# A change to a kernel

A Trainium2 kernel in Tile for eight cores. Each change is traced through the code before it is run; then its result is given, and at the end why.

## The inputs

From the reference program:

~~~python
D_MODEL = 1024
BATCH = 1
SEQ = 1024
DEPTH = 2
GRID_W = 64
CTX_LEN = 256
N_MIXERS = 2
MIXER_MLA = 0
MIXER_CONV = 1
N_A = (DEPTH + 1) // 2
N_B = DEPTH // 2
MLA_HEADS = 8
Q_LORA = 384
KV_LORA = 128
NOPE_DIM = 128
ROPE_DIM = 64
V_DIM = 128
QK_DIM = NOPE_DIM + ROPE_DIM
ROPE_THETA = 10000.0
Q_BLOCK = 128
CONV_WIDTH = 31
FFN_DIM = 2816
FFN_CONV_WIDTH = 3
EPS = 1e-6
kernel_name = "hybrid_mla_conformer_dit_block"
_drawn_inputs = setup_float32
def setup_float32(seed: int = 0) -> dict:
    key = jax.random.key(0)
    ks = iter(jax.random.split(key, 40))
    f32 = jnp.float32
    D = D_MODEL
    def nrm(shape, scale):
        return jax.random.normal(next(ks), shape, f32) * scale
    def gain(shape):
        return 1.0 + nrm(shape, 0.05)
    return {
        "x": nrm((BATCH, SEQ, D), 1.0),
        "c": nrm((BATCH, D), 1.0),
        "ctx": nrm((BATCH, CTX_LEN, D), 1.0),
        "c_ctx": nrm((D,), 1.0),
        "w_mod": nrm((DEPTH, D, 6 * D), 0.5 * D ** -0.5),
        "b_mod": nrm((DEPTH, 6 * D), 0.01),
        "g_pre_mix": gain((DEPTH, D)),
        "g_post_mix": gain((DEPTH, D)),
        "g_pre_ffn": gain((DEPTH, D)),
        "g_post_ffn": gain((DEPTH, D)),
        "mla_w_dqkv": nrm((N_A, D, Q_LORA + KV_LORA + ROPE_DIM), D ** -0.5),
        "mla_g_q": gain((N_A, Q_LORA)),
        "mla_w_uq": nrm((N_A, Q_LORA, MLA_HEADS * QK_DIM), Q_LORA ** -0.5),
        "mla_g_kv": gain((N_A, KV_LORA)),
        "mla_w_ukv": nrm((N_A, KV_LORA, MLA_HEADS * (NOPE_DIM + V_DIM)), KV_LORA ** -0.5),
        "mla_w_o": nrm((N_A, MLA_HEADS * V_DIM, D), (MLA_HEADS * V_DIM) ** -0.5),
        "cv_w_pw1": nrm((N_B, D, 2 * D), D ** -0.5),
        "cv_b_pw1": nrm((N_B, 2 * D), 0.01),
        "cv_w_dw": nrm((N_B, CONV_WIDTH, D), CONV_WIDTH ** -0.5),
        "cv_b_dw": nrm((N_B, D), 0.01),
        "cv_g_ln": gain((N_B, D)),
        "cv_b_ln": nrm((N_B, D), 0.01),
        "cv_w_pw2": nrm((N_B, D, D), D ** -0.5),
        "cv_b_pw2": nrm((N_B, D), 0.01),
        "ffn_w_up": nrm((DEPTH, D, 2 * FFN_DIM), D ** -0.5),
        "ffn_w_dw": nrm((DEPTH, FFN_CONV_WIDTH, 2 * FFN_DIM), FFN_CONV_WIDTH ** -0.5),
        "ffn_b_dw": nrm((DEPTH, 2 * FFN_DIM), 0.01),
        "ffn_w_down": nrm((DEPTH, FFN_DIM, D), FFN_DIM ** -0.5),
    }
def setup_float32(seed=0):
    import zlib
    import numpy as np
    out = dict(_drawn_inputs(seed))
    spreads = {}
    factors = {'g_pre_mix': 3.317,
     'g_post_mix': 2.821,
     'g_post_ffn': 2.79,
     'mla_g_q': 8.0,
     'mla_g_kv': 3.296,
     'cv_b_pw1': 30.586,
     'cv_b_dw': 22.934,
     'cv_g_ln': 3.549,
     'cv_b_ln': 38.613,
     'cv_b_pw2': 28.891,
     'ffn_b_dw': 8.0}
    for name, (base, spread) in spreads.items():
        noise = np.random.default_rng([zlib.crc32(name.encode()), seed]).standard_normal(out[name].shape)
        drawn = base * np.exp(spread * noise) if base else spread * noise
        out[name] = jnp.asarray(drawn.astype(out[name].dtype))
    for name, factor in factors.items():
        out[name] = (out[name] * factor).astype(out[name].dtype)
    return out
def setup_inputs():
    return {k: jnp.asarray(v).astype(jnp.bfloat16) for k, v in setup_float32(0).items()}
~~~

## The kernel

This version passes the check below. Parts that the changes do not touch are left out, as marked.

~~~python
import contextlib
import numpy as np
import concourse.bass as bass
import concourse.tile as tile
from concourse import mybir
F32 = mybir.dt.float32
BF = mybir.dt.bfloat16
AF = mybir.ActivationFunctionType
ALU = mybir.AluOpType
AX = mybir.AxisListType
GROUPS = [list(range(8))]
D = 1024
HALO = 2
W0 = 128 + 2 * HALO
CTXR = 32
XC = W0 + CTXR
QI = 8 * W0
NKEY = 1280
FF = 2816
FJ = 22
EPS = 1e-6
SM = float(1.0 / np.sqrt(192.0))
def input_shard_spec():
    return {"ctx": (None, ("core_a", "core_b", "hbm"), None)}
def _tables():
    n = 16
    inv = 10000.0 ** (-np.arange(n, dtype=np.float64) / n)
    pos = np.arange(1024)
    ang_r = (pos // 64)[:, None] * inv
    ang_c = (pos % 64)[:, None] * inv
    ang = np.concatenate([ang_r, ang_r, ang_c, ang_c], axis=-1)
    cos, sin = np.cos(ang), np.sin(ang)
    sign = np.where((np.arange(64) % 32) < 16, -1.0, 1.0)
    tab = np.zeros((8, 128, XC + 2), np.float32)
    for c in range(8):
        rows = (np.arange(W0) + 128 * c - HALO) % 1024
        tab[c, :64, :W0] = cos[rows].T
        tab[c, 64:, :W0] = (sin[rows] * sign).T
        tab[c, :64, W0:XC] = 1.0
        tab[c, :, XC] = 0.0 if c == 0 else 1.0
        tab[c, :, XC + 1] = 0.0 if c == 7 else 1.0
    return tab
def bc(ap, shape):
    return ap.to_broadcast(shape)
def kernel(tc, ins, outs):
    nc = tc.nc
    out = outs[0]
    act, vec, pool_e, pe, sp = nc.scalar, nc.vector, nc.gpsimd, nc.tensor, nc.sync
    tab_d = nc.inline_tensor(_tables(), name="rope_tab")
    pid_s = nc.sync.partition_id()
    pid_a = nc.scalar.partition_id()
    pid_v = nc.vector.partition_id()
    es = contextlib.ExitStack()
    with es:
        es.enter_context(tc.manual_schedule())
        wst = es.enter_context(tc.tile_pool(name="wst", bufs=7, side="right"))
        cst = es.enter_context(tc.tile_pool(name="cst", bufs=1))
        trk = es.enter_context(tc.tile_pool(name="trk", bufs=1))
        tmp = es.enter_context(tc.tile_pool(name="tmp", bufs=3))
        es_att = contextlib.ExitStack()
        att = es_att.enter_context(tc.tile_pool(name="att", bufs=1, side="right"))
        atp = es.enter_context(tc.tile_pool(name="atp", bufs=1, reuse_waits="tile"))
        def ptile(tag="P"):
            return atp.tile([128, NKEY], BF, name=tag, tag=tag, bufs=4 if tag == "P" else 2)
        def pview(shape, tag="P"):
            n = int(np.prod(shape[1:]))
            names = "abcd"[:len(shape) - 1]
            pat = "p (%s) -> p %s" % (" ".join(names), " ".join(names))
            return ptile(tag)[:, 0:n].rearrange(pat, **dict(zip(names, shape[1:])))
        esq = contextlib.ExitStack()
        qsd = esq.enter_context(tc.tile_pool(name="qsd", bufs=1))
        pools = [wst]
        cnt = [0]
        NB = [7, 3]
        def wtile():
            n = cnt[0]
            cnt[0] += 1
            if len(pools) > 1 and n % 11 >= 7:
                return pools[1].tile([128, 4096], BF, name="w2", tag="w2")
            return wst.tile([128, 4096], BF, name="w", tag="w")
        x = ins["x"]
        LNE, SIL = "natural_log_exp_and_others", "silu_and_others"
        act.preload_act_table_set(LNE)
        identf = cst.tile([128, 128], F32, name="identf")
        ones_f = qsd.tile([128, 128], F32, name="ones_f")
        pool_e.memset(ones_f[:], 1.0)
        pool_e.affine_select(out=identf[:], in_=ones_f[:], pattern=[[1, 128]], compare_op=ALU.is_equal, fill=0.0, base=0, channel_multiplier=-1)
        cc = qsd.tile([16, 128], BF, name="cc")
        sp.dma_start(out=cc[0:8, :], in_=ins["c"].rearrange("o (j p) -> (o j) p", p=128))
        sp.dma_start(out=cc[8:16, :], in_=ins["c_ctx"].rearrange("(j p) -> j p", p=128))
        xo = qsd.tile([128, D], BF, name="xo")
        xh = qsd.tile([36, D], BF, name="xh")
        sp.dma_start(out=xh[4:36, :], in_=ins["ctx"][0])
        sp.dma_start(out=xo[:], in_=x[0, bass.ds(pid_s * 128, 128), :])
        wmA = wtile()[:, 0:2048].rearrange("p (k n) -> p k n", k=8)
        sp.dma_start(out=wmA, in_=ins["w_mod"][0, :, bass.ds(pid_s * 256, 256)].rearrange("(k p) n -> p k n", p=128))
        act.dma_start(out=xh[0:2, :], in_=x[0, bass.ds(((pid_a + 7) % 8) * 128 + 126, 2), :])
        act.dma_start(out=xh[2:4, :], in_=x[0, bass.ds(((pid_a + 1) % 8) * 128, 2), :])
        v0 = qsd.tile([116, 128], BF, name="v0")
        pool_e.dma_start(out=v0[0:96, :], in_=ins["b_mod"].rearrange("l (j p) -> (l j) p", p=128))
        r0 = 96
        for nm, n in [("g_pre_mix", 16), ("mla_g_q", 3), ("mla_g_kv", 1)]:
            pool_e.dma_start(out=v0[r0:r0 + n, :], in_=ins[nm].rearrange("l (j p) -> (l j) p", p=128))
            r0 += n
        tab = cst.tile([128, XC + 2], F32, name="tab")
        sp.dma_start(out=tab[:], in_=tab_d[bass.ds(pid_s, 1), :, :].rearrange("o p c -> (o p) c"))
        wdk = qsd.tile([128, 8, 192], BF, name="wdk")
        sp.dma_start(out=wdk[:], in_=ins["mla_w_dqkv"][0, :, 384:576].rearrange("(k p) n -> p k n", p=128))
        ident = cst.tile([128, 128], BF, name="ident")
        vec.tensor_copy(out=ident[:], in_=identf[:])
        ones = cst.tile([128, 128], BF, name="ones")
        vec.memset(ones[:], 1.0)
        epsb = cst.tile([128, 1], F32, name="epsb")
        vec.memset(epsb[:], EPS)
        seed = cst.tile([128, 2], BF, name="seed")
        for i, nb in enumerate((7, 1)):
            vec.tensor_copy(out=seed[:, i:i + 1], in_=ones[:, bass.ds((pid_v + nb) % 8, 1)])
        junk = cst.tile([128, 512], BF, name="junk")
        vec.memset(junk[:], 0.0)
        dupm = qsd.tile([128, 2, 64], BF, name="dupm")
        vec.tensor_tensor(out=dupm[:, 0, :], in0=ident[:, 0:64], in1=ident[:, 64:128], op=ALU.add)
        vec.tensor_copy(out=dupm[:, 1, :], in_=dupm[:, 0, :])
        def preload(name):
            act.preload_act_table_set(name)
        es_ps = contextlib.ExitStack()
        ps = es_ps.enter_context(tc.tile_pool(name="ps0", bufs=8, space=bass.MemoryType.PSUM))
        def mmt(shape, dt=F32, p=None):
            return (p or ps).tile(shape, dt, name="mm", tag="mm")
        def warm(n, p=None):
            w = mmt([128, 512], F32, p)
            for _ in range(n):
                pe.matmul(w[:], lhsT=ones[:], rhs=junk[:], start=True, stop=True)
        cps = mmt([128, 16], BF)
        pe.transpose(cps[:], cc[:], ident[0:16, 0:16])
        cth = qsd.tile([128, 16], F32, name="cth")
        act.activation(out=cth[:], in_=cps[:], func=AF.Exp, scale=-1.0)
        vec.tensor_scalar(out=cth[:], in0=cth[:], scalar1=1.0, scalar2=None, op0=ALU.add)
        vec.reciprocal(out=cth[:], in_=cth[:])
        c32 = qsd.tile([128, 16], F32, name="c32")
        vec.tensor_tensor(out=c32[:], in0=cth[:], in1=cps[:], op=ALU.mult)
        cT = att.tile([128, 8, 4], BF, name="cT")
        c32v = c32[:].rearrange("p (a k) -> p k a", a=2)
        vec.tensor_copy(out=cT[:, :, 0:2], in_=c32v)
        vec.tensor_tensor(out=cT[:, :, 2:4], in0=c32v, in1=cT[:, :, 0:2], op=ALU.subtract)
        xT = trk.tile([128, 8, XC], F32, name="xT")
        sqx = tmp.tile([128, 8, XC], BF, name="sqx", tag="sqy", bufs=1)
        p2 = mmt([128, 8, 36], BF)
        for j in range(8):
            pe.transpose(p2[:, j, :], xh[:, 128 * j:128 * (j + 1)], ident[0:36, 0:36])
        vec.tensor_copy(out=xT[:, :, 0:2], in_=p2[:, :, 0:2])
        vec.tensor_copy(out=xT[:, :, 130:XC], in_=p2[:, :, 2:36])
        act.activation(out=sqx[:, :, 0:2], in_=p2[:, :, 0:2], func=AF.Square)
        act.activation(out=sqx[:, :, 130:XC], in_=p2[:, :, 2:36], func=AF.Square)
        for k in range(0, 8, 4):
            p1 = mmt([128, 4, 128], BF)
            for j in range(4):
                pe.transpose(p1[:, j, :], xo[:, 128 * (k + j):128 * (k + j + 1)], ident[:])
            vec.tensor_copy(out=xT[:, k:k + 4, 2:130], in_=p1[:])
            act.activation(out=sqx[:, k:k + 4, 2:130], in_=p1[:], func=AF.Square)
        warm(3)
        mps = mmt([128, 2, 4])
# ... lines 162 to 164 left out
        msA = qsd.tile([128, 2, 2], F32, name="msA")
        msA2 = qsd.tile([128, 2, 2], F32, name="msA2")
        vec.tensor_copy(out=msA2[:], in_=mps[:, :, 2:4])
        vec.tensor_tensor(out=msA[:], in0=mps[:, :, 0:2], in1=msA2[:], op=ALU.add)
        wdq = qsd.tile([128, 8, 384], BF, name="wdq")
        wukv = att.tile([128, 2048], BF, name="wukv")
        wuq = qsd.tile([128, 3, 1536], BF, name="wuq")
        mA = qsd.tile([128, 8, 4], F32, name="mA")
        with tc.collective(replica_groups=GROUPS, shared_outs=[mA[:]], sems=1, stream="a") as c1:
            (recv,) = c1.sems
            inc = c1.remote_dma_broadcast_einops(mA[:], msA[:].rearrange("p a b -> p (a b)"), remote_sem=recv, repeat="R p f -> S p R f")
            pool_e.memset(wdq[:, 0, 0:1], 0.0)
            c1.wait_inc(recv, inc, acquire=[mA[:]])
        sp.dma_start(out=wdq[:], in_=ins["mla_w_dqkv"][0, :, 0:384].rearrange("(k p) n -> p k n", p=128))
        sp.dma_start(out=wuq[:], in_=ins["mla_w_uq"][0].rearrange("(k p) n -> p k n", p=128))
        sp.dma_start(out=wukv[:], in_=ins["mla_w_ukv"][0])
        def rstd_from(ps_ap, n, wname, shape, dt=F32, bufs=4):
            r0 = tmp.tile(shape, F32, name=wname + "l", tag="rln", bufs=2)
            act.activation(out=r0[:], in_=ps_ap, func=AF.Ln, scale=1.0 / n, bias=epsb[:, 0:1])
            r = tmp.tile(shape, dt, name=wname, tag="rstd%s" % dt, bufs=bufs)
            act.activation(out=r[:], in_=r0[:], func=AF.Exp, scale=-0.5)
            return r
        sps = mmt([128, XC])
        for k in range(8):
            pe.matmul(sps[:], lhsT=ones[:], rhs=sqx[:, k, :], start=k == 0, stop=k == 7)
        rx = rstd_from(sps[:], D, "rx", [128, XC])
        v0T = cst.tile([128, 116], F32, name="v0T")
        p = mmt([128, 116], BF)
        pe.transpose(p[:], v0[:], ident[0:116, 0:116])
        vec.tensor_copy(out=v0T[:], in_=p[:])
# ... lines 195 to 199 left out
        wkr = qsd.tile([128, 8, 128], BF, name="wkr")
        vec.tensor_copy(out=wkr[:, :, 0:64], in_=wdk[:, :, 128:192])
        for b, sb_ in [(0, 16), (16, 0), (32, 48), (48, 32)]:
            vec.tensor_copy(out=wkr[:, :, 64 + b:64 + b + 16], in_=wdk[:, :, 128 + sb_:128 + sb_ + 16])
        wqr = qsd.tile([128, 3, 8, 128], BF, name="wqr")
        wuq_h = wuq[:].rearrange("p k (h c) -> p k h c", h=8)
        mAc = cst.tile([128, 2, 16], F32, name="mAc")
# ... lines 207 to 209 left out
        def affine_A(g_ap, scale_ap, name):
            t = cst.tile([128, 8], F32, name=name)
            vec.scalar_tensor_tensor(out=t[:], in0=scale_ap, scalar=1.0, in1=g_ap, op0=ALU.add, op1=ALU.mult)
            return t
        A0 = affine_A(g_pre_mix(0), mAc[:, 0, 8:16], "A0")
        A0c = affine_A(g_pre_mix(0), mAc[:, 1, 8:16], "A0c")
        xn = tmp.tile([128, 8, XC], F32, name="xn", tag="sqy", bufs=1)
        h32 = trk.tile([128, 8, XC], F32, name="h32", tag="actT")
        hT = qsd.tile([128, 8, XC], BF, name="hT")
        hL = qsd.tile([128, 8, XC], BF, name="hL")
        cs = [128, 8, CTXR]
        vec.tensor_tensor(out=xn[:, :, W0:XC], in0=xT[:, :, W0:XC], in1=bc(rx[:, W0:XC].unsqueeze(1), cs), op=ALU.mult)
# ... lines 222 to 234 left out
        sx0 = trk.tile([128, XC], F32, name="sx0", tag="sx", bufs=2)
        vec.tensor_copy(out=sx0[:], in_=sps[:])
        KC = XC - HALO
# ... lines 238 to 246 left out
        sqk = tmp.tile([128, KC], BF, name="sqk", tag="sqk", bufs=1)
# ... lines 248 to 250 left out
        send = qsd.tile([128, 2, 160], BF, name="send")
        kr2 = tmp.tile([128, KC], BF, name="kr2", tag="kr2", bufs=1)
        vec.tensor_tensor(out=kr2[:], in0=krp[:], in1=tab[:, HALO:XC], op=ALU.mult)
# ... lines 254 to 256 left out
        vec.tensor_copy(out=send[:, 1, 0:128], in_=kd[:, 0:128])
        vec.tensor_copy(out=send[:, 1, 128:160], in_=kd[:, 130:162])
# ... lines 259 to 261 left out
        for l, off, n, mul in [(0, 2048, 512, 512), (1, 0, 512, 768), (1, 512, 256, 768)]:
            v = wtile()[:, 0:8 * n].rearrange("p (k n) -> p k n", k=8)
            if l == 0:
                vec.memset(v[:, 0, 0:1], 0.0)
            sp.dma_start(out=v, in_=ins["w_mod"][l, :, bass.ds(pid_s * mul + off, n)].rearrange("(k p) n -> p k n", p=128))
            wmB_v.append((v, n))
        v1 = att.tile([96, 128], BF, name="v1")
        r0 = 0
        for nm, n in [("g_post_mix", 16), ("g_pre_ffn", 16), ("g_post_ffn", 16), ("cv_b_pw1", 16),
                      ("cv_b_dw", 8), ("cv_g_ln", 8), ("cv_b_ln", 8), ("cv_b_pw2", 8)]:
            sp.dma_start(out=v1[r0:r0 + n, :], in_=ins[nm].rearrange("l (j p) -> (l j) p", p=128))
            r0 += n
        v3 = att.tile([88, 4, 128], BF, name="v3")
        v4 = att.tile([128, 2, 128], BF, name="v4")
        for l in range(2):
            sp.dma_start(out=v3[:, 2 * l, :], in_=ins["ffn_w_dw"][l, 0:2, :].rearrange("t (j p) -> (t j) p", p=128))
            sp.dma_start(out=v3[0:44, 2 * l + 1, :], in_=ins["ffn_w_dw"][l, 2, :].rearrange("(j p) -> j p", p=128))
            sp.dma_start(out=v3[44:88, 2 * l + 1, :], in_=ins["ffn_b_dw"][l, :].rearrange("(j p) -> j p", p=128))
        sp.dma_start(out=v4[:, 0, :], in_=ins["cv_w_dw"][0, 0:16, :].rearrange("t (j p) -> (t j) p", p=128))
        sp.dma_start(out=v4[0:120, 1, :], in_=ins["cv_w_dw"][0, 16:31, :].rearrange("t (j p) -> (t j) p", p=128))
        wo = [wtile() for _ in range(2)]
        for i in range(2):
            sp.dma_start(out=wo[i][:].rearrange("p (k n) -> p k n", k=4),
                         in_=ins["mla_w_o"][0, 512 * i:512 * (i + 1), :].rearrange("(k p) n -> p k n", p=128))
        kv = att.tile([128, 2, 8, 160], BF, name="kv")
        with tc.collective(replica_groups=GROUPS, shared_outs=[kv[:]], sems=1, stream="a") as c2:
            (recv,) = c2.sems
            inc = c2.remote_dma_broadcast_einops(kv[:], send[:], remote_sem=recv, repeat="R p a f -> S p a R f")
            c2.wait_inc(recv, inc, acquire=[kv[:]])
        vec.tensor_copy(out=wqr[:, :, :, 0:64], in_=wuq_h[:, :, :, 128:192])
        for b, sb_ in [(0, 16), (16, 0), (32, 48), (48, 32)]:
            vec.tensor_copy(out=wqr[:, :, :, 64 + b:64 + b + 16], in_=wuq_h[:, :, :, 128 + sb_:128 + sb_ + 16])
        wukT = att.tile([128, 8, 128], BF, name="wukT")
        def wuk_transposes():
            for h4 in range(0, 8, 4):
                p = mmt([128, 4, 128], BF)
                for j in range(4):
                    h = h4 + j
                    pe.transpose(p[:, j, :], wukv[:, 256 * h:256 * h + 128], ident[:])
                act.activation(out=wukT[:, h4:h4 + 4, :], in_=p[:], func=AF.Copy)
        cqp = [mmt([128, W0]) for _ in range(3)]
        sqq = tmp.tile([128, 3, W0], BF, name="sqq", tag="sqq", bufs=1)
# ... lines 304 to 314 left out
        cqn = qsd.tile([128, 3, W0], BF, name="cqn")
        for m in range(3):
            vec.scalar_tensor_tensor(out=cqn[:, m, :], in0=cqp[m][:], scalar=gq[:, m:m + 1], in1=rq[:], op0=ALU.mult, op1=ALU.mult)
        qa = att.tile([128, QI], BF, name="qa")
        q2 = att.tile([128, QI], BF, name="q2")
        tabs = qsd.tile([128, W0], F32, name="tabs")
        vec.tensor_scalar(out=tabs[:], in0=tab[:, 0:W0], scalar1=SM, scalar2=None, op0=ALU.mult)
        def q_nope(h, pool=None):
            qp = mmt([128, W0], F32, pool)
            for k in range(3):
                pe.matmul(qp[:], lhsT=wuq[:, k, 192 * h:192 * h + 128], rhs=cqn[:, k, :], start=k == 0, stop=k == 2)
            qn = tmp.tile([128, W0], BF, name="qn", tag="qn")
            act.activation(out=qn[:], in_=qp[:], func=AF.Copy)
            ql = tmp.tile([128, W0], BF, name="ql", tag="ql")
            lo = lambda: vec.tensor_tensor(out=ql[:], in0=qp[:], in1=qn[:], op=ALU.subtract)
            if pool is None:
                lo()
                return h, qn, ql
            return (h, qn, ql), lo
        def q_rope(h, pool=None):
            rp = mmt([128, W0], F32, pool)
            for k in range(3):
                pe.matmul(rp[:], lhsT=wqr[:, k, h, :], rhs=cqn[:, k, :], start=k == 0, stop=k == 2)
            rot = lambda: vec.tensor_tensor(out=q2[:, W0 * h:W0 * (h + 1)], in0=rp[:], in1=tabs[:], op=ALU.mult)
            if pool is None:
                rot()
            return rot
        def q_absorb(h, hi, lo, pool=None):
            ap_ = mmt([128, W0], F32, pool)
            pe.matmul(ap_[:], lhsT=wukT[:, h, :], rhs=hi[:], start=True, stop=False)
            pe.matmul(ap_[:], lhsT=wukT[:, h, :], rhs=lo[:], start=False, stop=True)
            act.activation(out=qa[:, W0 * h:W0 * (h + 1)], in_=ap_[:], func=AF.Copy, scale=SM)
        qh = [q_nope(h) for h in range(3)]
        for h in range(4):
            q_rope(h)
            if h == 0:
                qh.append(q_nope(3))
            q_absorb(*qh[h])
        kvK = kv[:, 0, :, :].rearrange("p r f -> p (r f)")
        kvR = kv[:, 1, :, :].rearrange("p r f -> p (r f)")
        V = att.tile([128, 10, 128], BF, name="V")
        es_ps.close()
        def load_up(l, j2, wt=None):
            wt = wt or wtile()
            wv = wt[:].rearrange("p (k g n) -> p k g n", k=8, g=2)
            wu_d = ins["ffn_w_up"][l].rearrange("(k p) (g n) -> p k g n", p=128, g=2)
            for g in range(2):
                sp.dma_start(out=wv[:, :, g, :], in_=wu_d[:, :, g, 256 * j2:256 * (j2 + 1)])
            return wv
        es_ps = contextlib.ExitStack()
        psm = es_ps.enter_context(tc.tile_pool(name="psm", bufs=2, space=bass.MemoryType.PSUM, reuse_waits="tile"))
        es_sc = contextlib.ExitStack()
        psc = es_sc.enter_context(tc.tile_pool(name="psc", bufs=2, space=bass.MemoryType.PSUM, reuse_waits="tile"))
        oL = att.tile([128, QI], BF, name="oL")
        NT = (QI + 127) // 128
        def score_part(t, s, M, n0, n):
            pe.matmul(s[0:M, n0:n0 + n], lhsT=qa[:, 128 * t:128 * t + M], rhs=kvK[:, n0:n0 + n], start=True, stop=False)
            pe.matmul(s[0:M, n0:n0 + n], lhsT=q2[:, 128 * t:128 * t + M], rhs=kvR[:, n0:n0 + n], start=False, stop=True)
        def rowmax(s, M):
            nm = tmp.tile([128, 1], F32, name="nm", tag="nm")
            vec.tensor_reduce(out=nm[0:M, :], in_=s[0:M, 0:NKEY], axis=AX.X, op=ALU.max, negate=True)
            return nm
        def expo(s, M, nm):
            P = ptile()
            sm = tmp.tile([128, 1], F32, name="sm", tag="sm")
            act.activation(out=P[0:M, :], in_=s[0:M, 0:NKEY], func=AF.Exp, bias=nm[0:M, :], accum_out=sm[0:M, :])
            return P, M, sm
        def norm(P, M, sm):
            ri = tmp.tile([128, 1], F32, name="ri", tag="ri")
            vec.reciprocal(out=ri[0:M, :], in_=sm[0:M, :])
            vec.tensor_scalar(out=P[0:M, :], in0=P[0:M, :], scalar1=ri[0:M, :], scalar2=None, op0=ALU.mult)
        def pt_half(PT, P, M, half):
            p = mmt([128, 5, 128], BF, psm)
            t5 = 5 * half
            for j in range(5):
                pe.transpose(p[:, j, 0:M], P[0:M, 128 * (t5 + j):128 * (t5 + j + 1)], ident[0:M, 0:M])
            if half == 0:
                vec.tensor_copy(out=PT[:, t5:t5 + 5, 0:M], in_=p[:, :, 0:M])
            else:
                act.activation(out=PT[:, t5:t5 + 5, 0:M], in_=p[:, :, 0:M], func=AF.Copy)
        def pv2(t, PT, M):
            o = mmt([128, 128], F32, psm)
            for j in range(10):
                pe.matmul(o[:, 0:M], lhsT=V[:, j, :], rhs=PT[:, j, 0:M], start=j == 0, stop=j == 9)
            vec.tensor_copy(out=oL[:, 128 * t:128 * t + M], in_=o[:, 0:M])
        vT = cst.tile([128, 96], F32, name="vT")
        dwT = cst.tile([128, 4, 88], F32, name="dwT")
        cdT = cst.tile([128, 31 * 8], BF, name="cdT")
        mB = att.tile([128, 8, 10], F32, name="mB")
        msB = att.tile([128, 10], F32, name="msB")
        def ex_modB():
# ... lines 406 to 413 left out
            vec.memset(gate_t[:, 0:1], 0.0)
            with tc.collective(replica_groups=GROUPS, shared_outs=[mB[:]], sems=1, stream="a") as c3:
                (recv,) = c3.sems
                inc = c3.remote_dma_broadcast_einops(mB[:], msB[:], remote_sem=recv, repeat="R p f -> S p R f")
                c3.wait_inc(recv, inc, acquire=[mB[:]])
        def ex_V():
            for t5 in range(0, 10, 5):
                p = mmt([128, 5, 128], BF, psm)
                for j in range(5):
                    pe.transpose(p[:, j, :], kvK[:, 128 * (t5 + j):128 * (t5 + j + 1)], ident[:])
                if t5:
                    act.activation(out=V[:, t5:t5 + 5, :], in_=p[:], func=AF.Copy)
                else:
                    vec.tensor_copy(out=V[:, t5:t5 + 5, :], in_=p[:])
        def ex_v1():
            p = mmt([128, 96], BF, psm)
            pe.transpose(p[:], v1[:], ident[0:96, 0:96])
            act.activation(out=vT[:], in_=p[:], func=AF.Copy)
        def ex_v3():
            p = mmt([128, 4, 88], BF, psm)
            for i in range(4):
                pe.transpose(p[:, i, :], v3[:, i, :], ident[0:88, 0:88])
            act.activation(out=dwT[:], in_=p[:], func=AF.Copy)
        def ex_v4():
            p = mmt([128, 2, 128], BF, psm)
            pe.transpose(p[:, 0, :], v4[:, 0, :], ident[:])
            pe.transpose(p[:, 1, 0:120], v4[0:120, 1, :], ident[0:120, 0:120])
            act.activation(out=cdT[:, 0:128], in_=p[:, 0, :], func=AF.Copy)
            act.activation(out=cdT[:, 128:248], in_=p[:, 1, 0:120], func=AF.Copy)
# ... lines 443 to 449 left out
        b_pw2 = vT[:, 88:96]
        gate_t = wtile()
        extra = {1: ex_V, 2: ex_modB, 4: ex_v1, 5: ex_v3, 6: ex_v4}
        oT = att.tile([128, 8, W0], BF, name="oT")
        def heads(hs, p):
            for n, h in enumerate(hs):
                pe.matmul(p[:, n, :], lhsT=wukv[:, 256 * h + 128:256 * h + 256], rhs=oL[:, W0 * h:W0 * (h + 1)], start=n == 0, stop=n == len(hs) - 1)
            dst = oT[:, hs[0]:hs[-1] + 1, :]
            if hs[0] == 0:
                vec.tensor_copy(out=dst, in_=p[:, 0:len(hs), :])
            else:
                act.activation(out=dst, in_=p[:, 0:len(hs), :], func=AF.Copy)
        def wo_part(k0, k1, ms):
            for k in range(k0, k1):
                for m in ms:
                    pe.matmul(yw[m // 3][:, m % 3, :], lhsT=wo[k // 4][:, (k % 4) * 1024 + 128 * m:(k % 4) * 1024 + 128 * (m + 1)], rhs=oT[:, k, :],
                              start=k == 0 and m % 3 == 0, stop=k == 7 and m in (2, 5, 7))
        ex_, pt_, qn_ = {}, {}, {}
        for i in range(NT + 4):
            M = min(128, QI - 128 * i)
            live, tr = i < NT, 0 <= i - 3 < NT
            s = psc.tile([128, 1536], F32, name="sc", tag="sc") if live else None
# ... lines 472 to 478 left out
            if tr:
                P, Mt, _ = ex_[i - 3]
                PT = pview([128, 10, 128], "PT")
# ... lines 482 to 499 left out
            if i == 4:
                esq.close()
                pools.append(es.enter_context(tc.tile_pool(name="wst2", bufs=4, reuse_waits="tile")))
# ... lines 503 to 506 left out
            if i == NT:
                es_sc.close()
                psw = es_ps.enter_context(tc.tile_pool(name="psw", bufs=6, space=bass.MemoryType.PSUM, reuse_waits="tile"))
# ... lines 510 to 519 left out
        late = es.enter_context(tc.tile_pool(name="late", bufs=1, reuse_waits="tile"))
        m0c = cst.tile([128, 32], F32, name="m0c")
        m1c = cst.tile([128, 48], F32, name="m1c")
        pool_e.tensor_tensor(out=m0c[:].rearrange("p (r j) -> p r j", r=8), in0=mB[:, :, 0:4], in1=bmT[:, 16:48].rearrange("p (r j) -> p r j", r=8), op=ALU.add)
        pool_e.tensor_tensor(out=m1c[:].rearrange("p (r j) -> p r j", r=8), in0=mB[:, :, 4:10], in1=bmT[:, 48:96].rearrange("p (r j) -> p r j", r=8), op=ALU.add)
        def mul8(a, b, name, n=8):
            t = cst.tile([128, n], F32, name=name)
            pool_e.tensor_tensor(out=t[:], in0=a, in1=b, op=ALU.mult)
            return t[:]
        def aff8(g_ap, scale_ap, name):
            t = cst.tile([128, 8], F32, name=name)
            pool_e.tensor_scalar(out=t[:], in0=scale_ap, scalar1=1.0, scalar2=None, op0=ALU.add)
            pool_e.tensor_tensor(out=t[:], in0=t[:], in1=g_ap, op=ALU.mult)
            return t[:]
        C0m = mul8(g_post_mix(0), m0c[:, 0:8], "C0m")
        A0f = aff8(g_pre_ffn(0), m0c[:, 16:24], "A0f")
# ... lines 536 to 544 left out
        hb = cst.tile([128, 16], F32, name="hb")
        pool_e.tensor_scalar(out=hb[:], in0=b_pw1, scalar1=0.5, scalar2=None, op0=ALU.mult)
        deferred = []
        def run_deferred(n=1):
            for _ in range(n):
                if deferred:
                    deferred.pop(0)()
        xc = trk.tile([128, 2, 8, W0], BF, name="xc")
        GR = [(0, 3), (3, 6), (6, 8)]
        def chain(emit_y, groups, W, xin, sx, C, A, B, nxt=None, bias=None, edges=None, pool=None):
            st = mmt([128, 3, W], F32, pool or ps)
            sq = tmp.tile([128, 3, 8, W], BF, name="sqy", tag="sqy", bufs=1)
            xb, cy = xc[:, 0, :, 0:W], xc[:, 1, :, 0:W]
            def stats(*ms):
                for m in ms:
                    for i in range(3):
                        pe.matmul(st[:, i, :], lhsT=ones[:], rhs=sq[:, i, m, :], start=m == 0 and i == 0, stop=m == 7 and i == 2)
            def prods(m, n):
                vec.tensor_tensor(out=sq[:, 1:3, m:m + n, :], in0=bc(cy[:, m:m + n, :].unsqueeze(1), [128, 2, n, W]), in1=xc[:, :, m:m + n, 0:W], op=ALU.mult)
            for gi, ms in enumerate(groups):
                p = emit_y(ms)
                m0, n = ms[0], len(ms)
                if bias is None:
                    act.activation(out=sq[:, 0, m0:m0 + n, :], in_=p, func=AF.Square)
                else:
                    by, bcy = bias
                    for m in ms:
                        act.activation(out=sq[:, 0, m, :], in_=p[:, m - m0, :], func=AF.Square, bias=by[:, m:m + 1])
                for m in ms:
                    pm, b = p[:, m - m0, :], bias and bcy[:, m:m + 1]
                    if m in (0, 3):
                        act.activation(out=cy[:, m, :], in_=pm, func=AF.Identity if b else AF.Copy, scale=C[:, m:m + 1], **({"bias": b} if b else {}))
                    else:
                        vec.tensor_scalar(out=cy[:, m, :], in0=pm, scalar1=C[:, m:m + 1], scalar2=b, op0=ALU.mult, **({"op1": ALU.add} if b else {}))
                prods(m0, n)
                if gi:
                    stats(*groups[gi - 1])
            stats(*groups[-1])
            lr = tmp.tile([128, W], F32, name="lr", tag="rln", bufs=2)
            act.activation(out=lr[:], in_=st[:, 0, :], func=AF.Ln, scale=1.0 / D, bias=epsb[:, 0:1])
            r = tmp.tile([128, W], F32, name="ry", tag="rstd%s" % F32, bufs=4)
            act.activation(out=r[:], in_=lr[:], func=AF.Exp, scale=-0.5)
            rb = tmp.tile([128, W], BF, name="rb", tag="rr", bufs=2)
            act.activation(out=rb[:], in_=lr[:], func=AF.Exp, scale=-0.5)
            sn = trk.tile([128, W], F32, name="sn", tag="sx", bufs=2)
            t1 = tmp.tile([128, 8, W], BF, name="ct1", tag="ct1", bufs=1)
            def scale_y(g):
                k0, k1 = GR[g]
                vec.tensor_tensor(out=t1[:, k0:k1, :], in0=cy[:, k0:k1, :], in1=bc(rb[:].unsqueeze(1), [128, k1 - k0, W]), op=ALU.mult)
# ... lines 594 to 603 left out
            h = trk.tile([128, 8, W], BF, name="h", tag="h")
            masks = tab[:, XC:XC + 2]
            def scale_x(g):
                k0, k1 = GR[g]
                vec.tensor_tensor(out=t1[:, k0:k1, :], in0=t1[:, k0:k1, :], in1=bc(rxb[:].unsqueeze(1), [128, k1 - k0, W]), op=ALU.mult)
            def mask_h(g):
                if not edges:
                    return
                k0, k1 = GR[g]
                e0, e1 = edges
                hv = h[:, k0:k1, e0:e1 + 1:e1 - e0]
                vec.tensor_tensor(out=hv, in0=hv, in1=bc(masks.unsqueeze(1), [128, k1 - k0, 2]), op=ALU.mult)
            def add_b(k):
                if k in (1, 2, 5):
                    act.activation(out=h[:, k, :], in_=t1[:, k, :], func=AF.Identity, scale=A[:, k:k + 1], bias=B[:, k:k + 1])
                else:
                    vec.tensor_scalar(out=h[:, k, :], in0=t1[:, k, :], scalar1=A[:, k:k + 1], scalar2=B[:, k:k + 1], op0=ALU.mult, op1=ALU.add)
            scale_x(0)
# ... lines 622 to 633 left out
            xo_ = trk.tile([128, 8, W], F32, name="xres", tag="xres", bufs=2)
            def f(k):
                tx = tmp.tile([128, 2, W], F32, name="tx", tag="tx", bufs=2)
                pool_e.tensor_tensor(out=tx[:], in0=cy[:, k:k + 2, :], in1=bc(r[:].unsqueeze(1), [128, 2, W]), op=ALU.mult)
                deferred.insert(0, lambda: pool_e.tensor_tensor(out=xo_[:, k:k + 2, :], in0=tx[:], in1=xin[:, k:k + 2, :], op=ALU.add))
            for k in range(0, 8, 2):
                deferred.append(lambda k=k: f(k))
            lo, hi = nxt
            for k in range(0, 8, 2):
                deferred.append(lambda k=k: pool_e.tensor_copy(out=xc[:, 0, k:k + 2, 0:hi - lo], in_=xo_[:, k:k + 2, lo:hi]))
            return h, xo_, sn
        def ffn_up(l, h, W, first, hooks={}):
            Wo = W - 2
            at = trk.tile([128, FJ, Wo], BF, name="actT", tag="actT")
            pend = None
            nxt2 = []
            def second():
                if nxt2:
                    t3, p, w2, t2, W_ = nxt2.pop(0)
                    vec.scalar_tensor_tensor(out=t3[:], in0=p[:, 2:W_], scalar=w2, in1=t2[:], op0=ALU.mult, op1=ALU.add)
            def finish(j, res):
                sg = tmp.tile([128, Wo], BF, name="sg", tag="sg", bufs=3)
                act.activation(out=sg[:], in_=res[0][:], func=AF.Silu)
                pool_e.tensor_tensor(out=at[:, j, :], in0=sg[:], in1=res[1][:], op=ALU.mult)
                run_deferred()
            for j2 in range(FJ // 2):
                wv = load_up(l, j2, first if j2 == 0 else None)
                for jj in range(2):
                    j = 2 * j2 + jj
                    res = []
                    for g in range(2):
                        p = mmt([128, W], F32, ps)
                        for k in range(8):
                            pe.matmul(p[:], lhsT=wv[:, k, g, 128 * jj:128 * (jj + 1)], rhs=h[:, k, :], start=k == 0, stop=k == 7)
                        f = 22 * g + j
                        w0 = dwT[:, 2 * l, f:f + 1]
                        w1 = dwT[:, 2 * l, 44 + f:45 + f]
                        w2 = dwT[:, 2 * l + 1, f:f + 1]
                        bb = dwT[:, 2 * l + 1, 44 + f:45 + f]
                        t = tmp.tile([128, Wo], F32, name="t0", tag="t0", bufs=3)
                        act.activation(out=t[:], in_=p[:, 1:W - 1], func=AF.Identity, scale=w1, bias=bb)
                        t2 = tmp.tile([128, Wo], F32, name="t1", tag="t1", bufs=3)
                        vec.scalar_tensor_tensor(out=t2[:], in0=p[:, 0:W - 2], scalar=w0, in1=t[:], op0=ALU.mult, op1=ALU.add)
                        second()
                        t3 = tmp.tile([128, Wo], F32 if g == 0 else BF, name="t2%d" % g, tag="t2%d" % g, bufs=3)
                        nxt2.append((t3, p, w2, t2, W))
                        res.append(t3)
                    if pend:
                        finish(*pend)
                    pend = (j, res)
                    if j in hooks:
                        hooks[j]()
            second()
            finish(*pend)
            run_deferred(99)
            preload(LNE)
            wd = []
            for i in range(6):
                n = 4 if i < 5 else 2
                wt = wtile()
                v = wt[:, 0:n * 1024].rearrange("p (k n) -> p k n", k=n)
                sp.dma_start(out=v, in_=ins["ffn_w_down"][l, 512 * i:512 * i + 128 * n, :].rearrange("(k p) n -> p k n", p=128))
                wd.append(v)
            return at, wd
        def mm_wo(ms):
            wo_part(7 if ms[0] == 0 else 0, 8, ms)
            return yw[ms[0] // 3][:, 0:len(ms), :]
        for k in range(0, 8, 2):
            pool_e.tensor_copy(out=xc[:, 0, k:k + 2, :], in_=xT[:, k:k + 2, 0:W0])
# ... lines 703 to 705 left out
        ps = es_ps.enter_context(tc.tile_pool(name="ps2", bufs=8, space=bass.MemoryType.PSUM, reuse_waits="tile"))
        es_att.close()
        dgp = es.enter_context(tc.tile_pool(name="dgp", bufs=4, side="right", reuse_waits="tile"))
# ... lines 709 to 711 left out
        us = [late.tile([128, 4, 2, 15], BF, name="us%d" % i) for i in range(2)]
        ug = [ptile("PT")[:, 0:960].rearrange("p (r a b c) -> p r a b c", r=8, a=4, b=2) for i in range(2)]
        cdv = cdT[:].rearrange("p (t j) -> p t j", j=8)
        TS = 17
        def build_diag(j):
            nt = TS if j == 1 else 31
            dg = dgp.tile([128, nt, 128], BF, name="dg%d" % nt, tag="dg%d" % nt, bufs=1 if j == 1 else 4)
            pool_e.affine_select(out=dg[:], in_=bc(cdv[:, 0:nt, j].unsqueeze(2), [128, nt, 128]), pattern=[[0, nt], [1, 128]],
                                 compare_op=ALU.is_equal, fill=0.0, base=0, channel_multiplier=-1)
            return dg
        cdf = late.tile([128, 31, 2], F32, name="cdf")
        pool_e.tensor_copy(out=cdf[:], in_=cdv[:, :, 0:2])
        dgs = {}
        PEJ = [2, 3, 4, 5, 1, 6, 7]
        for j in PEJ[0:5]:
            dgs[j] = build_diag(j)
        GD = [(0, 1, 2), (3, 4, 5), (6,), (7,)]
        yt = [mmt([128, len(ms), W2], F32, ps) for ms in GD]
        JA = 6
        def down(gi, j0, j1):
            ms = GD[gi]
            for j in range(j0, j1):
                for m in ms:
                    pe.matmul(yt[gi][:, m - ms[0], :], lhsT=wd[j // 4][:, j % 4, 128 * m:128 * (m + 1)], rhs=at[:, j, :],
                              start=j == 0 and m == ms[0], stop=j == FJ - 1 and m == ms[-1])
        for j in range(JA):
            for gi in range(4):
                down(gi, j, j + 1)
        def mm_down(ms):
            gi = GD.index(ms)
            down(gi, JA, FJ)
            return yt[gi][:]
        crep = late.tile([128, 8, 128], F32, name="crep", tag="crep")
        pool_e.tensor_copy(out=crep[:], in_=bc(C1f.unsqueeze(2), [128, 8, 128]))
        h1, x2, sx = chain(mm_down, GD, W2, x1[:, :, 1:131], sx[:, 1:131], C0f, A1, B1, (0, 130))
        w1_d = ins["cv_w_pw1"][0].rearrange("(k p) (g n) -> p k g n", p=128, g=2)
        maskL, maskR = tab[:, XC:XC + 1], tab[:, XC + 1:XC + 2]
        def halo_in(i):
            js = slice(4 * i, 4 * i + 4)
            for mask, nb, side, c0 in [(maskL, 7, 1, 0), (maskR, 1, 0, 145)]:
                g = ug[i][:, bass.ds((pid_v + nb) % 8, 1), :, side, :].rearrange("p o a c -> p (o a) c")
                vec.tensor_scalar(out=u[:, js, c0:c0 + 15], in0=g, scalar1=mask, scalar2=None, op0=ALU.mult)
        for j2 in range(4):
            wt = wtile()
            wv = wt[:].rearrange("p (k g n) -> p k g n", k=8, g=2)
            for g in range(2):
                sp.dma_start(out=wv[:, :, g, :], in_=w1_d[:, :, g, 256 * j2:256 * (j2 + 1)])
            for jj in range(2):
                j = 2 * j2 + jj
                pa = mmt([128, W2], F32, ps)
                for k in range(8):
                    pe.matmul(pa[:], lhsT=wv[:, k, 0, 128 * jj:128 * (jj + 1)], rhs=h1[:, k, :], start=k == 0, stop=k == 7)
                pg = mmt([128, W2], F32, ps)
                for k in range(8):
                    pe.matmul(pg[:], lhsT=wv[:, k, 1, 128 * jj:128 * (jj + 1)], rhs=h1[:, k, :], start=k == 0, stop=k == 7)
                th = tmp.tile([128, W2], F32, name="th", tag="t0", bufs=3)
                act.activation(out=th[:], in_=pg[:], func=AF.Tanh, scale=0.5, bias=hb[:, 8 + j:9 + j])
                a2 = tmp.tile([128, W2], F32, name="a2", tag="t1", bufs=3)
                vec.tensor_scalar(out=a2[:], in0=pa[:], scalar1=0.5, scalar2=hb[:, j:j + 1], op0=ALU.mult, op1=ALU.add)
                vec.scalar_tensor_tensor(out=u[:, j, 15:145], in0=th[:], scalar=1.0, in1=a2[:], op0=ALU.add, op1=ALU.mult)
                run_deferred(2)
            if j2 == 3:
                halo_in(0)
            if j2 % 2:
                i = j2 // 2
                js = slice(4 * i, 4 * i + 4)
                vec.tensor_scalar(out=u[:, js, 15:16], in0=u[:, js, 15:16], scalar1=maskL, scalar2=None, op0=ALU.mult)
                vec.tensor_scalar(out=u[:, js, 144:145], in0=u[:, js, 144:145], scalar1=maskR, scalar2=None, op0=ALU.mult)
                vec.tensor_copy(out=us[i][:, :, 0, :], in_=u[:, js, 17:32])
                vec.tensor_copy(out=us[i][:, :, 1, :], in_=u[:, js, 128:143])
                with tc.collective(replica_groups=GROUPS, shared_outs=[ug[i]], sems=1, stream="a") as cu:
                    (recv,) = cu.sems
                    inc = cu.remote_dma_broadcast_einops(ug[i].rearrange("p r a b c -> p r (a b c)"), us[i][:].rearrange("p a b c -> p (a b c)"),
                                                         remote_sem=recv, repeat="R p f -> S p R f")
                    cu.wait_inc(recv, inc, acquire=[ug[i]])
        preload(LNE)
        wp2 = [wtile() for _ in range(2)]
        for i in range(2):
            sp.dma_start(out=wp2[i][:].rearrange("p (k n) -> p k n", k=4),
                         in_=ins["cv_w_pw2"][0, 512 * i:512 * (i + 1), :].rearrange("(k p) n -> p k n", p=128))
        gate_t = wtile()
        vec.memset(gate_t[:, 0:1], 0.0)
        halo_in(1)
        run_deferred(99)
        W3 = 130
        vv = pview([128, 8, W3])
        sqv = tmp.tile([128, 8, W3], BF, name="sqv", tag="sqy", bufs=1)
        st = mmt([128, 2, W3], F32, ps)
        acc = late.tile([128, 3, W3], F32, name="acc")
        streams = [[(0, t) for t in range(0, 16)], [(0, t) for t in range(16, 31)], [(1, t) for t in range(TS, 31)]]
        started = set()
        def dve_taps(n):
            for _ in range(n):
                i = max(range(3), key=lambda q: len(streams[q]))
                if not streams[i]:
                    return
                j, t = streams[i].pop(0)
                uu = u[:, j, t:t + W3]
                if i not in started:
                    started.add(i)
                    vec.tensor_scalar(out=acc[:, i, :], in0=uu, scalar1=cdf[:, t, j:j + 1], scalar2=b_dw[:, j:j + 1] if i != 1 else None, op0=ALU.mult, **({"op1": ALU.add} if i != 1 else {}))
                else:
                    vec.scalar_tensor_tensor(out=acc[:, i, :], in0=uu, scalar=cdf[:, t, j:j + 1], in1=acc[:, i, :], op0=ALU.mult, op1=ALU.add)
        order = []
        def conv_stats(j):
            first, last = not order, len(order) == 7
            order.append(j)
            pe.matmul(st[:, 0, :], lhsT=ones[:], rhs=vv[:, j, :], start=first, stop=False)
            pe.matmul(st[:, 1, :], lhsT=ones[:], rhs=sqv[:, j, :], start=False, stop=last)
        for i, j in enumerate(PEJ):
            dg = dgs[j] if j in dgs else build_diag(j)
            p = mmt([128, W3], F32, ps)
            nt = TS if j == 1 else 31
            for t in range(nt):
                pe.matmul(p[:], lhsT=dg[:, t, :], rhs=u[:, j, t:t + W3], start=t == 0, stop=t == nt - 1)
            dve_taps(8)
            if j == 1:
                p1 = p
            else:
                act.activation(out=vv[:, j, :], in_=p[:], func=AF.Identity, bias=b_dw[:, j:j + 1])
                act.activation(out=sqv[:, j, :], in_=p[:], func=AF.Square, bias=b_dw[:, j:j + 1])
            if i >= 2 and PEJ[i - 2] != 1:
                conv_stats(PEJ[i - 2])
        dve_taps(99)
        vec.tensor_tensor(out=vv[:, 0, :], in0=acc[:, 0, :], in1=acc[:, 1, :], op=ALU.add)
        vec.tensor_tensor(out=vv[:, 1, :], in0=p1[:], in1=acc[:, 2, :], op=ALU.add)
        act.activation(out=sqv[:, 0:2, :], in_=vv[:, 0:2, :], func=AF.Square)
        for j in (6, 7, 0, 1):
            conv_stats(j)
        mu = tmp.tile([128, W3], BF, name="mu", tag="mu", bufs=1)
        act.activation(out=mu[:], in_=st[:, 0, :], func=AF.Copy, scale=1.0 / D)
        var = tmp.tile([128, W3], F32, name="var", tag="rstd%s" % F32, bufs=4)
        act.activation(out=var[:], in_=st[:, 0, :], func=AF.Square, scale=1.0 / D)
        z = pview([128, 8, W3])
        tz = tmp.tile([128, 8, W3], BF, name="tz", tag="ct1", bufs=1)
        def center(g):
            k0, k1 = GR[g]
            vec.tensor_tensor(out=tz[:, k0:k1, :], in0=vv[:, k0:k1, :], in1=bc(mu[:].unsqueeze(1), [128, k1 - k0, W3]), op=ALU.subtract)
        vec.scalar_tensor_tensor(out=var[:], in0=st[:, 1, :], scalar=1.0 / D, in1=var[:], op0=ALU.mult, op1=ALU.subtract)
        center(0)
        vec.tensor_scalar(out=var[:], in0=var[:], scalar1=0.0, scalar2=None, op0=ALU.max)
        rl = rstd_from(var[:], 1, "rl", [128, W3], BF, 2)
        preload(SIL)
        center(1)
        center(2)
        for k0, k1 in GR:
            vec.tensor_tensor(out=tz[:, k0:k1, :], in0=tz[:, k0:k1, :], in1=bc(rl[:].unsqueeze(1), [128, k1 - k0, W3]), op=ALU.mult)
            for q in range(k0, k1):
                act.activation(out=z[:, q, :], in_=tz[:, q, :], func=AF.Silu, scale=g_ln[:, q:q + 1], bias=b_ln[:, q:q + 1])
        preload(LNE)
        yp = [mmt([128, len(ms), W3], F32, ps) for ms in GD]
        def pw2_part(gi, k0, k1):
            ms = GD[gi]
            for k in range(k0, k1):
                for m in ms:
                    pe.matmul(yp[gi][:, m - ms[0], :], lhsT=wp2[k // 4][:, (k % 4) * 1024 + 128 * m:(k % 4) * 1024 + 128 * (m + 1)], rhs=z[:, k, :],
                              start=k == 0 and m == ms[0], stop=k == 7 and m == ms[-1])
        for k in range(4):
            for gi in range(4):
                pw2_part(gi, k, k + 1)
        def mm_pw2(ms):
            gi = GD.index(ms)
            pw2_part(gi, 4, 8)
            return yp[gi][:]
        h3, x3, sx = chain(mm_pw2, GD, W3, x2[:, :, :], sx[:], C1m, A1f, B1f, (1, 129), (b_pw2, bc2), (0, 129))
        Crow = late.tile([128, 1024], F32, name="Crow")
        x3r = ptile()[:, 0:1024]
        def mk_crow():
            for q in range(2):
                p = mmt([128, 512], F32, ps)
                for k in range(4):
                    pe.matmul(p[:, 128 * k:128 * (k + 1)], lhsT=crep[:, 4 * q + k, :], rhs=identf[:], start=True, stop=True)
                act.activation(out=Crow[:, 512 * q:512 * (q + 1)], in_=p[:], func=AF.Copy)
        def mk_x3r():
            op = mmt([128, 1024], BF, ps)
            for k in range(8):
                pe.transpose(op[:, 128 * k:128 * (k + 1)], xc[:, 0, k, 0:128], ident[:])
            act.activation(out=x3r, in_=op[:], func=AF.Copy)
        at, wd = ffn_up(1, h3, W3, gate_t, {10: mk_crow, 20: mk_x3r})
        yr = [mmt([128, 512], F32, ps) for _ in range(2)]
        JL = 6
        for j in range(JL):
            for q in range(2):
                pe.matmul(yr[q][:], lhsT=at[:, j, :], rhs=wd[j // 4][:, j % 4, 512 * q:512 * (q + 1)], start=j == 0, stop=False)
        for q in range(2):
            for j in range(JL, FJ):
                pe.matmul(yr[q][:], lhsT=at[:, j, :], rhs=wd[j // 4][:, j % 4, 512 * q:512 * (q + 1)], start=False, stop=j == FJ - 1)
        ssq = tmp.tile([128, 2], F32, name="ssq", tag="ssq", bufs=1)
        yc = late.tile([128, 2, 512], F32, name="yc", tag="crep")
        for q in range(2):
            act.activation(out=junk[:], in_=yr[q][:], func=AF.Square, accum_out=ssq[:, q:q + 1])
            vec.tensor_tensor(out=yc[:, q, :], in0=yr[q][:], in1=Crow[:, 512 * q:512 * (q + 1)], op=ALU.mult)
        st1 = tmp.tile([128, 1], F32, name="st1", tag="st1", bufs=1)
        vec.tensor_tensor(out=st1[:], in0=ssq[:, 0:1], in1=ssq[:, 1:2], op=ALU.add)
        rf = rstd_from(st1[:], D, "rf", [128, 1])
        mine = pview([128, 2, 512])
        ev = [wtile()[:].rearrange("p (r f) -> p r f", r=8) for q in range(2)]
        ov = out[0].rearrange("(r p) (q f) -> p r q f", p=128, q=2)
        with tc.collective(replica_groups=GROUPS, shared_outs=ev, sems=2, stream="a") as c4:
            incs = []
            for q in range(2):
                vec.scalar_tensor_tensor(out=mine[:, q, :], in0=yc[:, q, :], scalar=rf[:, 0:1], in1=x3r[:, 512 * q:512 * (q + 1)], op0=ALU.mult, op1=ALU.add)
                incs.append(c4.remote_dma_broadcast_einops(ev[q], mine[:, q, :], remote_sem=c4.sems[q], repeat="R p f -> S p R f"))
            for q in range(2):
                c4.wait_inc(c4.sems[q], incs[q], acquire=[ev[q]])
        for q in range(2):
            sp.dma_start(out=ov[:, :, q, :], in_=ev[q])
        es_ps.close()
~~~

## The check

Each version is built for the chip and then run in the instruction-level simulator with its race detector on. The run must end, and the outputs must be finite and agree with the reference within bounds. A version can fail by a data race, a semaphore race, a deadlock, NaN or inf, wrong values, a read of memory that it has not written, or a refusal by the build. The simulator fills memory that was never written with NaN and refuses most reads of bytes that still belong to an earlier tile. Tile gives a tile its slot at its first write; tiles of one tag take their slots in the order in which the code first writes them, while other ready work may be reordered; a deadlock over slots is found when the kernel is built. The race detector takes semaphore waits and drains, with what follows from them, as order. Queue order serves between TensorE's matmuls and transposes, except in the row-tile case below; on another engine it does not order a compute instruction's write after an earlier compute instruction's read, whatever the distance. It also counts as data races, when nothing orders them, two engines on one PSUM bank and 32-partition quadrant, reads included; two matmuls from different row tiles of one tiling mode into one bank and quadrant; and two Pool instructions in which different Q7 cores both read or both write the same 16 partitions, the cores being counted from each operand's start partition. A wait on an engine's compute instruction covers its earlier compute instructions. Most reads of SBUF or PSUM bytes last written under another tensor's name are refused, padding included.

## Change 1, to the kernel above

~~~diff
--- before.py
+++ after.py
@@ -3,6 +3,7 @@
 import concourse.bass as bass
 import concourse.tile as tile
 from concourse import mybir
+from concourse.replica_groups import get_cc_xor_peer_info
 F32 = mybir.dt.float32
 BF = mybir.dt.bfloat16
 AF = mybir.ActivationFunctionType
@@ -907,13 +908,23 @@
         mine = pview([128, 2, 512])
         ev = [wtile()[:].rearrange("p (r f) -> p r f", r=8) for q in range(2)]
         ov = out[0].rearrange("(r p) (q f) -> p r q f", p=128, q=2)
+        def to_rank0(core, node):
+            return get_cc_xor_peer_info(core, core % 8, node_id_4=node)
         with tc.collective(replica_groups=GROUPS, shared_outs=ev, sems=2, stream="a") as c4:
-            incs = []
             for q in range(2):
                 vec.scalar_tensor_tensor(out=mine[:, q, :], in0=yc[:, q, :], scalar=rf[:, 0:1], in1=x3r[:, 512 * q:512 * (q + 1)], op0=ALU.mult, op1=ALU.add)
-                incs.append(c4.remote_dma_broadcast_einops(ev[q], mine[:, q, :], remote_sem=c4.sems[q], repeat="R p f -> S p R f"))
-            for q in range(2):
-                c4.wait_inc(c4.sems[q], incs[q], acquire=[ev[q]])
+                sp.dma_start(out=ov[:, 0, q, :], in_=mine[:, q, :])
+            for arm in tc.SwitchCoreId([mybir.EngineType.Pool], n=128):
+                me = arm.logical % 8
+                if me:
+                    peer = to_rank0(arm.logical, arm.node_id_4)
+                    for q in range(2):
+                        c4.remote_dma(ev[q][:, me, :], mine[:, q, :], remote_sem=c4.sems[q], pid=peer.peer_pid, routing_id=peer.peer_routing_id, dma_engine_mask=peer.peer_dma_mask)
+                else:
+                    c4.wait_entry_barrier(synchronizes=[mine])
+                    inc = sum(bin(to_rank0(arm.logical + r, arm.node_id_4).peer_dma_mask).count("1") for r in range(1, 8))
+                    for q in range(2):
+                        c4.wait_inc(c4.sems[q], inc, acquire=[ev[q]])
         for q in range(2):
-            sp.dma_start(out=ov[:, :, q, :], in_=ev[q])
+            sp.dma_start(out=ov[:, 1:8, q, :], in_=ev[q][:, 1:8, :])
         es_ps.close()
~~~

### Trace

1. The diff, hunk by hunk.
- Import: adds `get_cc_xor_peer_info`; no memory is touched.
- `to_rank0(core, node)`: a build-time helper that looks up the peer of a core under xor with `core % 8`.
- Collective c4: same groups, `shared_outs=ev`, two semaphores. The two broadcasts of `mine[:, q, :]` (each [128, 512] bf16) into `ev[q]` go away, and so do the two `wait_inc` calls that every core ran.
- Added: `sp.dma_start(out=ov[:, 0, q, :], in_=mine[:, q, :])` on every core, twice.
- Added: a `SwitchCoreId` on Pool with 128 arms. Arms with `me` nonzero send; arms with `me == 0` wait for the entry barrier and for the sums.
- Last loop: `ov[:, 1:8, q, :]` from `ev[q][:, 1:8, :]` replaces the whole `ev[q]`; it stays outside the switch.

2. The peer arithmetic. For core 5, `core % 8` is 5 and 5 xor 5 is 0. For core 13, 13 xor 5 is 8, the first core of the second group. So each sender targets the core whose low three bits are zero, which is rank 0 of its eight. On arm 0 the sum runs over `arm.logical + r` for r = 1..7, the same seven senders, with the same helper and the same mask. Whether a remote DMA raises the remote semaphore by the population count of its mask, the Trainium skill does not say for this call. It does say that each participating engine posts its own +1, which agrees with a sum of popcounts. Per q there are seven senders on `c4.sems[q]`, one semaphore per q, and the wait asks for the full sum. No smaller set of increments can meet it.

3. Does rank 0 get every slot it reads? Sender 1 writes `ev[0][:, 1, :]`, sender 4 writes `ev[0][:, 4, :]`, sender 7 writes `ev[0][:, 7, :]`; the same holds for `ev[1]`. The final read takes indices 1 to 7. Index 0 has no writer, and the row it would have held is stored directly from `mine`. On core 0 that row is core 0's own token block, so `ov[:, 0]` holds rows 0 to 127. The two stores hit disjoint rows of `out`. On rank 0 the data path is complete, and `acquire=[ev[q]]` precedes the SP read.

4. Is `mine` written before its new reader? `vec.scalar_tensor_tensor(out=mine[:, q, :], ...)` fills 512 columns on 128 partitions, then the SP DMA reads those same columns. Tile adds the wait from VectorE to the SP queue. The operand is SBUF bf16 and `out` takes a bf16 row of 512, so nothing is cast on the HWDGE queue. The two readers of `mine`, the SP store and the remote send, only read; nobody writes `mine` afterwards.

5. Can the entry barrier hang? Rank 0 sends nothing, and its arm calls `wait_entry_barrier(synchronizes=[mine])` explicitly. Senders enter the collective on all cores, so the ready signals are raised by all eight. No arm waits on something that only a later instruction of that same arm supplies. The printed lines give no cycle; the builder's handling of the barrier in the sender arms is not visible here.

6. The removed waits. Before, every core received eight blocks, waited with `c4.wait_inc(c4.sems[q], incs[q], acquire=[ev[q]])` and then read `ev[q]`. Now the receive and the wait exist only on rank 0. Question: who writes `ev[q][:, 1:8, :]` on core 3 before `sp.dma_start(out=ov[:, 1:8, q, :], in_=ev[q][:, 1:8, :])`?
- Local instructions: none. `ev` comes from `wtile()[:].rearrange(...)` and has no memset and no load.
- Remote instructions: the only `remote_dma` calls go to `peer.peer_pid`, which step 2 shows to be rank 0. Nothing arrives at core 3.
- The read on core 3 is not guarded: it follows the `with` block and is on SP, whereas the switch covers `[mybir.EngineType.Pool]` only.
So cores 1 to 7 each read 7 × 512 columns per q that nothing has written under the name of `ev[q]`.

7. What bytes lie there? Counting the printed `wtile()` calls: wmA is n = 0, the w_mod tiles 1 to 3, wo 4 and 5, gate_t 6, the first `ffn_up` takes 7 to 16 plus 17 to 22, pw1 23 to 26, wp2 27 and 28, gate_t 29, the second `ffn_up` 30 to 39 plus 40 to 45, and `ev` 46 and 47. The residues 46 % 11 = 2 and 47 % 11 = 3 are below 7, so both come from `wst`, the 31st and 32nd tiles of seven slots. Seven places earlier are n = 35 and 36, the `ffn_w_up` tiles for layer 1, j2 = 6 and 7. Left-out lines could shift the count, but after this many rounds each slot has held a weight tile in either pool. The bytes are therefore old weights under another tile's name, not fresh memory.

8. Could the declaration `shared_outs=ev` make these bytes count as written on cores 1 to 7? It names a destination; it moves no data. The check refuses most reads of bytes last written under another tensor's name, and on these cores the last writer is a weight load. The previous version needed no such credit, because its broadcast truly wrote `ev[q]` on all cores. No printed line closes the question, so the suspicion stands.

9. Correction of scope in step 3: the store `ov[:, 0, q, :]` is right only on rank 0. On core 3 it would put token rows 384 to 511 into rows 0 to 127 of that core's output, and the rest would be weights. If each core's output is compared, that is also wrong values, but it would show only after the refused read. If only rank 0's output is compared, this consequence disappears, while the read itself still runs on seven cores.

10. Remaining places. No new pool tag or PSUM bank is used, so space does not change. `ev[q][:, 1:8, :]` is a [128, 7, 512] view that matches `ov[:, 1:8, q, :]` in shape. Partitions are dim 0 on the SBUF side.

11. Weighing. Rank 0's path holds together by steps 2 and 3. The unguarded read of `ev` on the seven sending cores is met on every schedule, since no write to it exists there. Wrong output on those cores comes later. The forecast is a refused read of memory still holding another tile's data; the residual doubt is whether the collective's declaration counts as a write on non-receiving cores.

Verdict before the run: it reads memory that it has not written, or goes out of bounds (chance of passing: 22 in 100).

### Result

The version read memory that it had not written, or went out of bounds.

~~~text
concourse.bass_interp.WorkerFailure: Worker process crashed during simulation: 2 (exit code 1), 3 (exit code 1), 4 (exit code 1), 6 (exit code 1), 7 (exit code 1)
Worker 2 raised RuntimeError: Attempt to read data for sbuf tensor w_3992 (id: 587) accessed memory that's potentially conflicting with
- w_3560 (line 81, id: 499)
(The other workers' errors are in this exception's `raised`, and on stderr.)
~~~

## Trying a fix

Step 6 found this fault: on worker 2 the last `sp.dma_start` reads `ev[q][:, 1:8, :]`, tensor `w_3992`, where no peer wrote, over older `w_3560`. The gathered rows may be stored only on rank 0; step 9's row store has the same missing guard.

~~~diff
--- before.py
+++ after.py
@@ -914,5 +914,4 @@
             for q in range(2):
                 vec.scalar_tensor_tensor(out=mine[:, q, :], in0=yc[:, q, :], scalar=rf[:, 0:1], in1=x3r[:, 512 * q:512 * (q + 1)], op0=ALU.mult, op1=ALU.add)
-                sp.dma_start(out=ov[:, 0, q, :], in_=mine[:, q, :])
             for arm in tc.SwitchCoreId([mybir.EngineType.Pool], n=128):
                 me = arm.logical % 8
@@ -926,5 +925,6 @@
                     for q in range(2):
                         c4.wait_inc(c4.sems[q], inc, acquire=[ev[q]])
-        for q in range(2):
-            sp.dma_start(out=ov[:, 1:8, q, :], in_=ev[q][:, 1:8, :])
+                    for q in range(2):
+                        pool_e.dma_start(out=ov[:, 0, q, :], in_=mine[:, q, :])
+                        pool_e.dma_start(out=ov[:, 1:8, q, :], in_=ev[q][:, 1:8, :])
         es_ps.close()
~~~

Both stores now run only in rank 0's arm, on Pool, the one engine the switch covers; there the read of `ev[q]` waits for that arm's count. Cores 1 to 7 read no unreceived slot. They also store no output, so a check that compares every core's output would now show missing values. A wrong popcount total in `inc` could show as a deadlock or a race that the first refusal hid. Those two doubts remain. Chance of passing: 62 in 100.

The patched version passed the check.

The run confirms that the refused read is gone, and that rows which cores 1 to 7 no longer store are not judged; the patched version was not run on a chip. The patch cures the fault and keeps the sends to rank 0. It gives up the early SP store of `mine`, whose move no run tested alone. A second switch after the collective might also hold the gathered store; that was not run.

## Why change 1 failed

The rule comes from the check: most reads of bytes last written under another tensor's name are refused, this store's among them. In the original kernel the two broadcasts filled all eight blocks of `ev` on every core before the store read them.

On a chip the copy would move old weights into the rows 128 to 1023 that cores 1 to 7 store, and leave rank 0 intact (not run): the objection is the checker's.

The trace in hindsight. Step 6 decided it. Two of its statements are false: "the wait exist only on rank 0" and "The read on core 3 is not guarded". The join pads the sender arms to rank 0's count, so the read after it does wait, but on a padded count that brings no bytes. Step 11's "unguarded read" repeats this. Step 1's arms that "wait for the entry barrier and for the sums" are wrong as to the sums: `wait_inc` holds nothing inside the arm, and it is the dependent read that waits for the count.

Step 7's count recounts correctly from the printed lines: n = 46 and 47, with n = 35 and 36 seven `wst` places earlier. As it says itself, left-out lines could shift it; the message's older name shows only that the earlier tile came from `wst`, which agrees.

The result settles step 8: `shared_outs` is no write. The passing run bears out step 2's popcount and step 5's barrier in the simulator. Step 9's wrong rows are gone from the patched version, where cores 1 to 7 store nothing.

To carry over. When a broadcast to all cores becomes sends to only some of them, check on each other core who writes the receive buffer before any read of it that this core still runs; the padded count at the join delivers no data.
